# A change to a kernel

A Trainium2 kernel in raw Bass. Each change is traced through the code before it is run; then its result is given, and at the end why.

## The inputs

From the reference program:

~~~python
D_MODEL = 1024
BATCH = 1
SEQ = 512
DEPTH = 1
NSA_HEADS = 8
NSA_KV_GROUPS = 2
NSA_HEAD_DIM = 64
CMP_LEN = 32
CMP_STRIDE = 16
CMP_HIDDEN = 256
SEL_BLOCK = 64
SEL_TOPK = 16
WINDOW = 512
MLA_HEADS = 8
MLA_NOPE = 64
MLA_ROPE = 32
MLA_V = 64
MLA_Q_RANK = 384
MLA_KV_RANK = 256
ROPE_THETA = 10000.0
D_FF = 4 * D_MODEL
Q_BLOCK = 128
EPS = 1e-6
FORCE_BONUS = 1000.0
NSA_HG = NSA_HEADS // NSA_KV_GROUPS
NSA_Q_DIM = NSA_HEADS * NSA_HEAD_DIM
NSA_KV_DIM = NSA_KV_GROUPS * NSA_HEAD_DIM
IN_SPLITS = (NSA_Q_DIM, NSA_KV_DIM, NSA_KV_DIM, NSA_KV_DIM, NSA_KV_DIM, NSA_KV_DIM, NSA_KV_DIM,
             3 * NSA_HEADS, MLA_Q_RANK, MLA_KV_RANK, MLA_ROPE, D_MODEL, D_MODEL)
IN_DIM = sum(IN_SPLITS)
MIX_WIDTH = D_MODEL
M_HEADS = 4
M_HEAD_DIM = (MIX_WIDTH // 2) // M_HEADS
M_WIDTH = M_HEADS * M_HEAD_DIM
CONV_WIDTH = 4
CHUNK = 64
D_HEADS = 4
D_HEAD_DIM = (MIX_WIDTH // 2) // (2 * D_HEADS)
D_WIDTH = D_HEADS * 2 * D_HEAD_DIM
P_HEADS = 8
N_KEYS = 128
P_TOPK = 16
def setup_inputs(seed=0):
    out = dict(first_inputs(seed))
    for name, value in second_inputs(seed + 1).items():
        if name != "x":
            out[name + "_2"] = value
    return out
def setup_inputs(seed=0):
    import zlib
    import numpy as np
    out = dict(_drawn_inputs(seed))
    spreads = {}
    factors = {'b_ada': 3.286,
     'g_mix': 4.855,
     'pe_ck': 8.0,
     'w_ck1': 2.669,
     'pe_cv': 6.224,
     'g_cq': 8.0,
     'g_ckv': 8.0,
     'ada_b_2': 3.416,
     'norm1_g_2': 8.0,
     'conv_b_2': 25.184,
     'mlstm_norm_g_2': 8.0,
     'lambda_q1_2': 3.866,
     'lambda_k1_2': 3.61,
     'lambda_q2_2': 4.738,
     'lambda_k2_2': 4.072,
     'diff_norm_g_2': 8.0,
     'norm2_g_2': 8.0,
     'peer_w_query_2': 3.432,
     'peer_sub_keys_2': 3.425,
     'peer_u_2': 3.867,
     'peer_v_2': 3.453,
     'final_g_2': 8.416}
    for name, (base, spread) in spreads.items():
        noise = np.random.default_rng([zlib.crc32(name.encode()), seed]).standard_normal(out[name].shape)
        drawn = base * np.exp(spread * noise) if base else spread * noise
        out[name] = __import__('jax').numpy.asarray(drawn.astype(out[name].dtype))
    for name, factor in factors.items():
        out[name] = (out[name] * factor).astype(out[name].dtype)
    return out
~~~

## The kernel

This version passes the check below. Parts that the changes do not touch are left out, as marked.

~~~python
from contextlib import ExitStack
import numpy as np
import concourse.bass as bass
from concourse import mybir
ALU = mybir.AluOpType
ACT = mybir.ActivationFunctionType
AXX = mybir.AxisListType.X
F32 = mybir.dt.float32
U32 = mybir.dt.uint32
P = 128
D = 1024
S = 512
T = S // P
KD = D // P
FF = 4 * D
EPS = 1e-6
BIG = 1e30
NH, NG, HG, DH = 8, 2, 4, 64
NC = S // 16 - 1
# ... lines 20 to 22 left out
MH = 4
PH, PK, NKEY = 8, 16, 128
NEXP = NKEY * NKEY
# ... lines 26 to 37 stand in the diff
_b = _m = _e = 0
for _name, _blocks in STREAM:
    BLOCK0[_name], MM0[_name], EV0[_name] = _b, _m, _e
# ... lines 41 to 44 left out
PARAMS = [("c", 8), ("b_ada", 48), ("g_mix", 8), ("g_mlp", 8), ("g_cq", 3), ("g_ckv", 2), ("c2", 8),
          ("ada_b2", 48), ("n1g", 8), ("n2g", 8), ("convw", 32), ("convb", 8), ("mng", 4), ("dng", 1),
          ("ck2", 128), ("cv2", 128), ("pek", 16), ("pev", 16), ("gb_i", 1), ("gb_f", 1), ("g_final", 8), ("lam", 256)]
PCOL, _o = {}, 0
for _n, _w in PARAMS:
    PCOL[_n] = _o
    _o += _w
NPRM = _o
CONSTS = [("ident", 128), ("mask", 512), ("rope", 512), ("sel", 512), ("iota", 16)]
# ... lines 54 to 57 left out
NCST = _o
NORMS = [("x", 8), ("cq", 3), ("ckv", 2), ("mid", 8), ("fin", 8), ("n1", 8), ("n2", 8)]
# ... lines 60 to 63 left out
def build(nc, ap, out):
    with ExitStack() as ctx:
        def sb(name, shape, dt=F32):
            return ctx.enter_context(nc.sbuf_tensor(name, shape, dt))
        def sem(name):
            return ctx.enter_context(nc.semaphore(name))
        PS = ctx.enter_context(nc.psum_tensor("PS", [P, 8, 512], F32))
        ring = [sb(f"ring{i}", [P, BLK]) for i in range(2)]
        xT = sb("xT", [P, KD, S])
        hT = sb("hT", [P, KD, S])
        prm = sb("prm", [P, NPRM])
        cst = sb("cst", [P, NCST])
        ones = sb("ones", [P, P])
# ... lines 77 to 82 stand in the diff
        arena = sb("arena", [P, ARENA])
        def area(kib, *dims, parts=P):
            n = int(np.prod(dims))
            o = int(kib * 256)
            assert o + n <= ARENA, (kib, dims)
            a = arena[0:parts, o:o + n]
            if len(dims) == 2:
                return a.rearrange("p (a b) -> p a b", a=dims[0])
            if len(dims) == 3:
                return a.rearrange("p (a b c) -> p a b c", a=dims[0], b=dims[1])
            return a
        def prow(name, a=0, b=None, rows=slice(0, P)):
            w = dict(PARAMS)[name]
            return prm[rows, PCOL[name] + a:PCOL[name] + (w if b is None else b)]
        def const(name, rows=slice(0, P)):
            return cst[rows, CCOL[name]:CCOL[name] + dict(CONSTS)[name]]
        ident = const("ident")
# ... lines 100 to 105 left out
        alibi = area(72, 8, S)
        biasc = area(88, T, 8, NC)
# ... lines 108 to 111 left out
        probT = area(116, 2, S)
        otok = area(120, S)
        otmp = area(122, S)
# ... lines 115 to 121 stand in the diff
        aT = area(0, 32, S)
        rbuf = area(64, 2, S)
        uT = area(0, 8, S + 3)
# ... lines 125 to 133 left out
        catT = hT
        pq = area(0, 16, S)
# ... lines 136 to 160 left out
        def small(a, n, rows=slice(0, P)):
            return smalls[rows, a:a + n]
        hid = small(0, 124)
        hb = small(124, 2)
        kcT = small(126, NC)
# ... lines 166 to 176 left out
        ssf = small(84, 4)
        loaded = sem("loaded")
        ready = sem("constants_ready")
# ... lines 180 to 185 stand in the diff
        nrm_sq, nrm_mm, nrm_ms, nrm_rt, nrm_h = (sem(n) for n in ("nrm_sq", "nrm_mm", "nrm_ms", "nrm_rt", "nrm_h"))
        stored = sem("stored")
        class Own:
# ... lines 189 to 200 left out
        def fence(eng, name):
            k = fences[name] = fences.get(name, 0) + 1
            eng.drain().then_inc(stage_done, 1)
            eng.wait_ge(stage_done, 3 * k)
        def tile(i):
            return slice(i * P, (i + 1) * P)
        def bank(b, n=512, rows=slice(0, P)):
            return PS[rows, b, 0:n]
        def block_arrived(pe, n):
            pe.wait_ge(w_loaded[n % 2], 16 * (n // 2 + 1))
        def norm_act(act, name, src, n, dst=None, shift=None):
            b, k = NORM0[name]
            for c in range(n):
                if b + c >= 2:
                    act.wait_ge(nrm_mm, b + c - 1)
                act.activation(sq[:, c % 2, :], src(c), ACT.Square).then_inc(nrm_sq, 1)
            act.wait_ge(nrm_ms, k + 1)
            act.activation(rstd[:, :], rstd[:, :], ACT.Sqrt).then_inc(nrm_rt, 1)
            if shift is not None:
                for c in range(n):
                    act.wait_ge(nrm_h, b + c + 1)
                    act.activation(dst(c), dst(c), ACT.Identity, bias=shift(c))
        def norm_pe(pe, name, n):
# ... lines 224 to 226 left out
            for c in range(n):
                pe.wait_ge(nrm_sq, b + c + 1)
                pe.matmul(bank(7), ones[:, :], sq[:, c % 2, :], start=(c == 0), stop=(c == n - 1)).then_inc(nrm_mm, 1)
        def norm_dve(dve, own, name, src, n, dst, gain):
# ... lines 231 to 234 left out
            dve.tensor_scalar(rstd[:, :], bank(7), 1.0 / (n * P), EPS, ALU.mult, ALU.add).then_inc(nrm_ms, 1)
            dve.wait_ge(nrm_rt, k + 1)
            own(dve.reciprocal(rstd[:, :], rstd[:, :]))
# ... lines 238 to 256 stand in the diff
            o = bank(j % 2, n) if dst is None else dst
            for a, (l, r) in enumerate(zip(lhs, rhs)):
                ins = pe.matmul(o, l, r, start=(a == 0), stop=(a == len(lhs) - 1))
            ins.then_inc(mm_done, 1)
        def layer_pe(pe, name, nblk, kc, act_in):
            per = BLK // kc // P
            for n in range(nblk):
                g = BLOCK0[name] + n
                block_arrived(pe, g)
                w = ring[g % 2][:, :].rearrange("p (k m) -> p k m", k=kc)
                for m in range(per):
                    chunk_pe(pe, name, n * per + m, [w[:, k, m * P:(m + 1) * P] for k in range(kc)],
                             [act_in(k) for k in range(kc)])
        def layer_pe_loop(pe, name, nblk, kc, act_in):
            per = BLK // kc // P
            with pe.Fori(0, nblk // 2) as i:
                for s in range(2):
                    pe.wait_ge(w_loaded[s], i * 16 + 16 * (BLOCK0[name] // 2 + 1))
                    w = ring[s][:, :].rearrange("p (k m) -> p k m", k=kc)
                    for m in range(per):
                        j = s * per + m
                        pe.wait_ge(evac, i * (2 * per) + EV0[name] + j - 1)
                        for k in range(kc):
                            ins = pe.matmul(bank(j % 2), w[:, k, m * P:(m + 1) * P], act_in(k),
                                            start=(k == 0), stop=(k == kc - 1))
                        ins.then_inc(mm_done, 1)
# ... lines 283 to 395 left out
        def softmax_unit(t, q, k, bias, scale, v, o, rsum):
            n = (t + 1) * P
            return dict(
# ... lines 399 to 402 left out
                exp=lambda act, b: act.activation(prob[:, b, 0:n], sneg[:, b, 0:n], ACT.Exp, scale=-1.0,
                                                  bias=nmx[:, b:b + 1], accum_out=rsum),
# ... lines 405 to 498 left out
        def nsa_finish(dve, own, t):
# ... lines 500 to 509 left out
            dve.tensor_tensor(otok, otok, otmp, ALU.add).then_inc(nsa.tok_ready, 1)
# ... lines 511 to 516 left out
        def head_ms(dve, own, att):
            own(dve.tensor_tensor(otmp, otok, otok, ALU.mult))
            own(dve.tensor_reduce(ss4[:, 0:4], heads(otmp, MH), AXX, ALU.add))
            dve.tensor_scalar(ss4[:, 0:4], ss4[:, 0:4], 1.0 / P, EPS, ALU.mult, ALU.add).then_inc(att.ms_ready, 1)
# ... lines 521 to 560 left out
        c_stk, c_mm, c_pe, c_hid, c_out = (sem(n) for n in ("cmp_stacked", "cmp_hidden", "cmp_bias", "cmp_silu", "cmp_out"))
# ... lines 562 to 569 left out
        silu_c = sem("silu_c")
# ... lines 571 to 580 left out
        block = ctx.enter_context(nc.Block())
        @block.sync
        def _(sp):
            for n in range(NBLK):
                if n >= 2:
                    sp.wait_ge(mm_done, MM_THROUGH[n - 2])
                sp.dma_start(ring[n % 2][:, :], ap["wstream"][n]).then_inc(w_loaded[n % 2], 16)
            for t in range(T):
                sp.wait_ge(fin_ok, t + 1)
                sp.dma_start(out[t * P:(t + 1) * P, :], acc[:, 0, :]).then_inc(stored, 16)
# ... lines 591 to 600 stand in the diff
                g = BLOCK0[name] + n
                block_arrived(pe, g)
# ... lines 603 to 608 stand in the diff
            fence(pe, "pe")
            norm_pe(pe, "cq", 3)
            norm_pe(pe, "ckv", 2)
            pe.wait_ge(g_sig, 1)
            for t in range(T):
                ins = pe.transpose(PS[:, 6, 24 * t:24 * t + 24], sq[0:24, 0, tile(t)], ident[0:24, 0:24])
            ins.then_inc(g_turn, 1)
            fence(pe, "pe")
            block_arrived(pe, BLOCK0["uq"])
            w = ring[BLOCK0["uq"] % 2][:, 0:3 * D].rearrange("p (k m) -> p k m", k=3)
            for h in range(NH):
                chunk_pe(pe, "uq", h, [w[:, k, tile(h)] for k in range(3)], [cqT[:, k, :] for k in range(3)])
            block_arrived(pe, BLOCK0["ukv"])
            w = ring[BLOCK0["ukv"] % 2][:, 0:2 * D].rearrange("p (k m) -> p k m", k=2)
            for c in range(4):
                chunk_pe(pe, "uq", 8 + c, [w[:, k, tile(c)] for k in range(2)], [ckvT[:, k, :] for k in range(2)])
            for t in range(T):
                chunk_pe(pe, "uq", 12 + t, [ckvT[:, k, tile(t)] for k in range(2)], [w[:, k, 512:1024] for k in range(2)])
            fence(pe, "pe")
            for r in range(2):
# ... lines 629 to 645 stand in the diff
                    for g in range(NG):
                        for hc in range(2):
                            ins = pe.matmul(PS[g * DH:(g + 1) * DH, 0, 128:128 + NC], prow("ck2", hc * DH, (hc + 1) * DH),
                                            hid[:, hc * 62 + g * NC:hc * 62 + (g + 1) * NC], start=(hc == 0), stop=(hc == 1))
                    ins.then_inc(c_mm, 1)
                else:
                    for g in range(NG):
                        for hc in range(2):
                            ins = pe.matmul(PS[0:NC, 1, 128 + g * DH:128 + (g + 1) * DH],
                                            hid[:, hc * 62 + g * NC:hc * 62 + (g + 1) * NC],
                                            prow("cv2", hc * DH, (hc + 1) * DH), start=(hc == 0), stop=(hc == 1))
                    ins.then_inc(c_mm, 1)
            fence(pe, "pe")
            nsa.pe(pe)
# ... lines 660 to 667 stand in the diff
            w = ring[BLOCK0["om"] % 2][:, :].rearrange("p (k m) -> p k m", k=4)
            for m in range(8):
                chunk_pe(pe, "on", 8 + m, [w[:, k, tile(m)] for k in range(4)], [omT[:, k, :] for k in range(4)])
            fence(pe, "pe")
            layer_pe(pe, "out1", 2, KD, lambda k: yT[:, k, :])
# ... lines 673 to 675 left out
            layer_pe_loop(pe, "fc1", 8, KD, lambda k: hT[:, k, :])
            fence(pe, "pe")
            layer_pe_loop(pe, "fc2", 8, 32, lambda k: aT[:, k, :])
            fence(pe, "pe")
# ... lines 680 to 687 stand in the diff
                g = BLOCK0[name] + n
                block_arrived(pe, g)
                w = ring[g % 2][:, :].rearrange("p (k m) -> p k m", k=KD)
                if n < 5:
                    for m in range(4):
                        chunk_pe(pe, name, 4 * n + m, [w[:, k, tile(m)] for k in range(KD)], [hT[:, k, :] for k in range(KD)])
                elif n == 5:
                    chunk_pe(pe, name, 20, [w[:, k, 0:P] for k in range(KD)], [hT[:, k, :] for k in range(KD)])
                else:
                    for t in range(T):
                        chunk_pe(pe, name, 21 + 4 * (n - 6) + t, [hT[:, k, tile(t)] for k in range(KD)],
# ... lines 699 to 701 left out
            for h in range(MH):
                ins = pe.matmul(PS[:, h, :], const("sel", slice(0, 4))[:, tile(h)], grow[0:4, 4, :], start=True, stop=True)
            ins.then_inc(gr_pe, 1)
            pe.wait_ge(gr_act, 3)
            for t in range(T):
                pe.transpose(PS[:, 4, 8 * t:8 * t + 4], grow[0:4, 6, tile(t)], ident[0:4, 0:4])
                ins = pe.transpose(PS[:, 4, 8 * t + 4:8 * t + 8], grow[0:4, 7, tile(t)], ident[0:4, 0:4])
# ... lines 709 to 714 left out
            layer_pe(pe, "out2", 2, KD, lambda k: catT[:, k, :])
            fence(pe, "pe")
            norm_pe(pe, "n2", KD)
            fence(pe, "pe")
            layer_pe_loop(pe, "pq", 4, KD, lambda k: hT[:, k, :])
            fence(pe, "pe")
            for b in range(16):
                src = xT if b < 8 else hT
                t, half = (b % 8) // 2, b % 2
                if b >= 4:
                    pe.wait_ge(tt_ev, b - 3)
                for c in range(4):
# ... lines 727 to 733 stand in the diff
            block_arrived(pe, BLOCK0["sk"])
            w = ring[BLOCK0["sk"] % 2][:, 0:16 * NKEY].rearrange("p (c n) -> p c n", c=16)
            for t in range(T):
                if t > 0:
                    pe.wait_ge(pk_ev, t)
                for c in range(16):
                    ins = pe.matmul(PS[:, c // 4, tile(c % 4)], pq[:, c, tile(t)], w[:, c, :], start=True, stop=True)
                ins.then_inc(mm_done, 1)
# ... lines 742 to 751 stand in the diff
            for j in range(18):
                act.wait_ge(mm_done, MM0[n] + j + 1)
                if j < 14:
                    act.activation(zT[:, j, :], bank(j % 2), ACT.Copy).then_inc(evac, 1)
                else:
                    act.activation(vtok[:, j - 14, :], bank(j % 2, 256), ACT.Copy).then_inc(evac, 1)
            fence(act, "act")
            norm_act(act, "cq", lambda c: zT[:, 8 + c, :], 3)
            norm_act(act, "ckv", lambda c: zT[:, 11 + c, :], 2)
# ... lines 761 to 766 left out
            for r in range(2):
                act.wait_ge(c_pe, 1 + r)
                act.wait_ge(c_mm, r) if r else None
                for hc in range(2):
                    act.activation(hid[:, hc * 62:(hc + 1) * 62], PS[:, 2 * r + hc, 0:2 * NC], ACT.Silu,
                                   bias=hb[:, hc:hc + 1]).then_inc(c_hid, 1)
# ... lines 773 to 777 left out
            with act.Fori(0, 2) as i:
                for j in range(8):
                    act.wait_ge(mm_done, i * 8 + (MM0["gab"] + j + 1))
                    act.activation(gT[:, bass.ds(i * 8 + j, 1), :].rearrange("p a n -> p (a n)"), bank(j % 2),
# ... lines 782 to 785 left out
            norm_act(act, "mid", lambda c: xT[:, c, :], KD, lambda c: hT[:, c, :], lambda c: modc[:, 24 + c:25 + c])
            fence(act, "act")
            with act.Fori(0, 4) as i:
                for j in range(8):
                    act.wait_ge(evac, i * 8 + (EV0["fc1"] + j + 1))
                    act.activation(aT[:, bass.ds(i * 8 + j, 1), :].rearrange("p a n -> p (a n)"), rbuf[:, j % 2, :],
                                   ACT.Square).then_inc(fc_sq, 1)
            fence(act, "act")
# ... lines 794 to 801 stand in the diff
                act.wait_ge(mm_done, MM0[n] + j + 1)
                if j < 8:
                    ins = act.activation(uT[:, j, 3:S + 3], bank(j % 2), ACT.Copy)
                elif j < 12:
                    ins = act.activation(mo[:, j - 8, :], bank(j % 2), ACT.Sigmoid)
                elif j < 20:
                    ins = act.activation(dqk[:, j - 12, :], bank(j % 2), ACT.Copy)
                elif j == 20:
                    ins = act.activation(zG, bank(j % 2), ACT.Copy)
                elif j < 25:
                    ins = act.activation(mv[:, j - 21, :], bank(j % 2), ACT.Copy)
                else:
                    ins = act.activation(dv[:, j - 25, :], bank(j % 2), ACT.Copy)
                ins.then_inc(evac, 1)
            for c in range(8):
                act.wait_ge(cv_sum, c + 1)
                act.activation(qk2[:, c, :], qk2[:, c, :], ACT.Silu, bias=prow("convb", c, c + 1))
# ... lines 819 to 821 left out
            act.activation(grow[32:36, 1, :], grow[32:36, 1, :], ACT.Ln, bias=1.0).then_inc(gr_act, 1)
# ... lines 823 to 831 left out
            fence(act, "act")
            mls.act(act)
            fence(act, "act")
# ... lines 835 to 841 stand in the diff
                    act.wait_ge(mm_done, i * 8 + (MM0["pq"] + j + 1))
                    act.activation(pq[:, bass.ds(i * 8 + j, 1), :].rearrange("p a n -> p (a n)"), bank(j % 2),
                                   ACT.Copy).then_inc(evac, 1)
            fence(act, "act")
            for b in range(16):
                act.wait_ge(tt_pe, b + 1)
                dst = xtok if b < 8 else h2tok
                act.activation(dst[:, (b % 8) // 2, (b % 2) * 512:(b % 2 + 1) * 512], bank(b % 4), ACT.Copy).then_inc(tt_ev, 1)
            fence(act, "act")
            for t in range(T):
                act.wait_ge(mm_done, MM0["sk"] + t + 1)
# ... lines 853 to 864 left out
                act.wait_ge(fin_ms, t + 1)
                act.activation(ssf[:, 0:1], ssf[:, 0:1], ACT.Sqrt).then_inc(fin_rt, 1)
        @block.vector
# ... lines 868 to 879 stand in the diff
            fence(dve, "dve")
            rope_k, rope_s = slice(64, 96), slice(96, 128)
            def rotate(src, dst):
                own(dve.tensor_tensor(rt[rope_k, 0, :], src[rope_k, :], const("rope", rope_k), ALU.mult))
                own(dve.tensor_tensor(rt[rope_k, 1, :], src[rope_s, :], const("rope", rope_s), ALU.mult))
                return dve.tensor_tensor(dst, rt[rope_k, 0, :], rt[rope_k, 1, :], ALU.add)
            own(rotate(zT[:, 13, :], km[rope_k, 0, :]))
            own(dve.tensor_copy(km[rope_k, 1:8, :], km[rope_k, 0:1, :].to_broadcast([32, 7, S])))
            for j in range(16):
                dve.wait_ge(mm_done, MM0["uq"] + j + 1)
                b = bank(j % 2)
# ... lines 891 to 899 left out
            fence(dve, "dve")
            for r in range(2):
                src = zT[:, 6 + r, :]
# ... lines 903 to 925 stand in the diff
                if j < 8:
                    dve.tensor_tensor(yT[:, j, :], gT[:, j, :], bank(j % 2), ALU.mult).then_inc(evac, 1)
                else:
                    if j == 8:
                        dve.wait_ge(evac, EV0["on"] + 8)
                    if j >= 10:
                        dve.wait_ge(y_tmp, j - 9)
                    dve.tensor_tensor(ytmp[:, j % 2, :], gT[:, j, :], bank(j % 2), ALU.mult).then_inc(evac, 1)
# ... lines 934 to 945 stand in the diff
            norm_dve(dve, own, "mid", lambda c: xT[:, c, :], KD, lambda c: hT[:, c, :], lambda c: scl[:, c:c + 1])
            fence(dve, "dve")
            for j in range(2):
                dve.memset(rbuf[:, j, :], 0.0).then_inc(fc_sq, 1)
            dve.wait_ge(fc_sq, 2)
            with dve.Fori(0, 4) as i:
                for j in range(8):
                    dve.wait_ge(mm_done, i * 8 + (MM0["fc1"] + j + 1))
# ... lines 954 to 965 stand in the diff
            own(dve.memset(uT[:, :, 0:3], 0.0))
            for c in range(8):
                dve.wait_ge(evac, EV0["in2"] + c + 1)
                for j in range(4):
                    wj = prow("convw", 4 * c + j, 4 * c + j + 1)
                    src = uT[:, c, j:j + S]
                    if j == 0:
                        own(dve.tensor_scalar(qk2[:, c, :], src, wj, None, ALU.mult))
                    else:
                        ins = dve.scalar_tensor_tensor(out=qk2[:, c, :], in0=src, scalar=wj, in1=qk2[:, c, :],
                                                       op0=ALU.mult, op1=ALU.add)
# ... lines 977 to 980 left out
            f = slice(32, 36)
            own(dve.tensor_scalar(grow[f, 0, :], zG[f, :], prow("gb_f", rows=f), None, ALU.add))
# ... lines 983 to 989 left out
            own(dve.tensor_tensor_scan(grow[r4, 2, :], grow[r4, 1, :], grow[r4, 0, :], 0.0, ALU.mult, ALU.add))
            own(dve.scalar_tensor_tensor(out=grow[r4, 4, :], in0=zG[r4, :], scalar=prow("gb_i", rows=r4), in1=grow[r4, 2, :],
                                         op0=ALU.add, op1=ALU.subtract))
            own(dve.memset(grow[r4, 1, :], 0.0))
            own(dve.tensor_tensor_scan(grow[r4, 5, :], grow[r4, 4, :], grow[r4, 1, :], 0.0, ALU.max, ALU.add))
            dve.tensor_tensor(grow[r4, 3, :], grow[r4, 2, :], grow[r4, 5, :], ALU.add).then_inc(gr, 1)
            for a in range(2):
                own(dve.tensor_tensor_reduce(otmp[:, 0:64], prow("lam", 128 * a, 128 * a + 64), prow("lam", 128 * a + 64, 128 * a + 128),
                                             1.0, 0.0, ALU.mult, ALU.add, lamc[:, a:a + 1]))
# ... lines 999 to 1001 left out
            own(dve.tensor_scalar(lamc[:, 4:5], lamc[:, 6:7], 0.2, None, ALU.add))
            dve.wait_ge(gr_act, 4)
            for h in range(MH):
                own(dve.tensor_tensor(abcm[:, h, :].rearrange("p (t s) -> p t s", t=T), abc[:, h, :].rearrange("p (t s) -> p t s", t=T),
                                      mask[:, 3 * P:].unsqueeze(1).to_broadcast([P, T, P]), ALU.add))
            fence(dve, "dve")
            mls.dve(dve, own)
# ... lines 1009 to 1017 stand in the diff
            fence(dve, "dve")
            fence(dve, "dve")
            def top16(src, src2, val, idx):
                own(dve.max(val[:, 0:8], src))
                own(dve.max_index(idx[:, 0:8], val[:, 0:8], src))
                own(dve.match_replace(src2, val[:, 0:8], src, -3e38))
                own(dve.max(val[:, 8:16], src2))
                own(dve.max_index(idx[:, 8:16], val[:, 8:16], src2))
            for t in range(T):
# ... lines 1027 to 1031 left out
                for h in range(PH):
                    own(dve.tensor_tensor(cand[:, h, :].rearrange("p (a b) -> p a b", a=PK),
                                          tkv[:, 2 * h, :].unsqueeze(2).to_broadcast([P, PK, PK]),
                                          tkv[:, 2 * h + 1, :].unsqueeze(1).to_broadcast([P, PK, PK]), ALU.add))
# ... lines 1036 to 1054 left out
                dve.tensor_tensor(g3, f3, f3[:, :, 0:1].to_broadcast([P, PH, PK]), ALU.subtract).then_inc(pk_mx, 1)
# ... lines 1056 to 1058 left out
                dve.tensor_tensor(g3, g3, sm8[:, 1, :].unsqueeze(2).to_broadcast([P, PH, PK]), ALU.mult).then_inc(top_done, 1)
# ... lines 1060 to 1063 left out
            for t in range(T):
                base = 2 * t * NI
                with dve.Fori(0, NI) as i:
                    for j in range(GRP):
# ... lines 1068 to 1070 left out
                        dve.tensor_tensor_reduce(ubuf[:, j, :], ubuf[:, j, :], h2tok[:, t, :], 1.0, 0.0,
                                                 ALU.mult, ALU.add, dots8[:, j:j + 1]).then_inc(u_used, 1)
# ... lines 1073 to 1080 left out
                with dve.Fori(0, NI) as i:
# ... lines 1082 to 1084 left out
                    for j in range(GRP):
# ... lines 1086 to 1088 left out
                        dve.scalar_tensor_tensor(out=acc[:, j % 2, :], in0=ubuf[:, j, :], scalar=w8[:, j:j + 1],
                                                 in1=acc[:, j % 2, :], op0=ALU.mult, op1=ALU.add).then_inc(u_used, 1)
# ... lines 1091 to 1094 left out
                own(dve.tensor_tensor(a0, a0, a1, ALU.add))
                own(dve.tensor_tensor(a0, a0, g2row, ALU.mult))
                own(dve.tensor_tensor(a0, a0, x, ALU.add))
                own(dve.tensor_tensor_reduce(a1, a0, a0, 1.0, 0.0, ALU.mult, ALU.add, ssf[:, 1:2]))
                dve.tensor_scalar(ssf[:, 0:1], ssf[:, 1:2], 1.0 / D, EPS, ALU.mult, ALU.add).then_inc(fin_ms, 1)
                dve.wait_ge(fin_rt, t + 1)
                own(dve.reciprocal(ssf[:, 2:3], ssf[:, 0:1]))
                dve.scalar_tensor_tensor(out=a0, in0=a0, scalar=ssf[:, 2:3], in1=fgrow, op0=ALU.mult, op1=ALU.mult)\
# ... lines 1103 to 1108 stand in the diff
                t, table = ph // 2, ap["peer_u"] if ph % 2 == 0 else ap["peer_v"]
                with pool.Fori(0, NI) as i:
                    for half in range(2):
# ... lines 1112 to 1117 left out
                        for j in range(a, b):
                            pool.indirect_dma_start(ubuf[:, j, :], None, table,
                                                    bass.IndirectOffsetOnAxis(ap=idx8[:, j:j + 1], axis=0))\
                                .then_inc(u_land[j], 16)
def lay_out(inp):
    f32 = np.float32
    w = {k: np.asarray(v) for k, v in inp.items()}
# ... lines 1125 to 1127 left out
    def block(m, k):
        b = np.zeros((P, BLK), f32)
        b[:, :k * m.shape[1]] = kparts(m, k).reshape(P, -1)
        return b
    def blocks(m, k, width):
        return [block(m[:, i:i + width], k) for i in range(0, m.shape[1], width)]
    def swap(m):
        return np.concatenate([m[:, 16:32], m[:, 0:16]], axis=1)
    wi = w["w_in"]
    q, kc, vc, ks, vs, kw, vw, zg, qd, kvd, kr, ga, gb = np.split(
        wi, np.cumsum([512, 128, 128, 128, 128, 128, 128, 24, 384, 256, 32, D]).tolist(), axis=1)
    qch = [q[:, h * DH:(h + 1) * DH] for c in range(HG) for h in (c, HG + c)]
    in1 = np.concatenate(qch + [ks, kw, kc, vc, qd, kvd, zg, np.zeros((D, 40), f32), kr, swap(kr), vs, vw], axis=1)
    uq = w["w_uq"]
    uqh = []
    for h in range(8):
        m = uq[:, h * 96:(h + 1) * 96]
        uqh += [m, swap(m[:, 64:96])]
    mq, mk, mv, mo, mi, mf, dq, dk, dv = np.split(
# ... lines 1147 to 1161 stand in the diff
    def cols(v):
        return v.reshape(-1, P).T
    def rows(v, at):
        a = np.zeros((P, 1), f32)
        a[at:at + len(v), 0] = v
        return a
    lam = np.concatenate([w["lambda_q1_2"], w["lambda_k1_2"], w["lambda_q2_2"], w["lambda_k2_2"]])
    params = dict(
        c=cols(w["c"]), b_ada=cols(w["b_ada"]), g_mix=cols(w["g_mix"]), g_mlp=cols(w["g_mlp"]), g_cq=cols(w["g_cq"]),
        g_ckv=cols(w["g_ckv"]), c2=cols(w["c_2"]), ada_b2=cols(w["ada_b_2"]), n1g=cols(w["norm1_g_2"]),
        n2g=cols(w["norm2_g_2"]), convw=w["conv_w_2"].reshape(4, 8, P).transpose(2, 1, 0).reshape(P, 32),
        convb=cols(w["conv_b_2"]), mng=cols(w["mlstm_norm_g_2"]), dng=cols(w["diff_norm_g_2"]),
        ck2=kparts(w["w_ck2"], 2).reshape(P, 128), cv2=kparts(w["w_cv2"], 2).reshape(P, 128),
        pek=w["pe_ck"].reshape(16, P).T, pev=w["pe_cv"].reshape(16, P).T,
# ... lines 1176 to 1182 stand in the diff
def shape_tables():
    f32 = np.float32
    p = np.arange(P)[:, None]
    back = p - (np.arange(S)[None, :] - (S - P))
    mask = np.where(back >= 0, 0.0, -BIG)
    slope = 2.0 ** -(np.arange(NH) + 1.0)
    alibi = np.where(back[:, None, :] >= 0, -8.0 * slope[None, :, None] * back[:, None, :], -BIG)
    t = np.arange(T)[None, :, None] * P + p[:, :, None]
    far = t - (np.arange(NC) * CMP_STRIDE + CMP_END0)[None, None, :]
    biasc = np.where(far[:, :, None, :] >= 0, -8.0 * slope[None, None, :, None] * far[:, :, None, :], -BIG)
    inv = (f32(10000.0) ** (-np.arange(16, dtype=f32) / f32(16))).astype(f32)
    ang = (np.arange(S, dtype=f32)[None, :] * inv[:, None]).astype(f32)
    rope = np.zeros((P, S))
    rope[64:80], rope[80:96] = np.cos(ang), np.cos(ang)
    rope[96:112], rope[112:128] = -np.sin(ang), np.sin(ang)
    sel = np.zeros((P, S))
# ... lines 1199 to 1213 left out
~~~

## The check

Each version is built for the chip and then run in the instruction-level simulator with its race detector on. The run must end, and the outputs must be finite and agree with the reference within bounds. A version can fail by a data race, a semaphore race, a deadlock, NaN or inf, wrong values, a read of memory that it has not written, or a refusal by the build. The simulator fills memory that was never written with NaN and refuses most reads of bytes that still belong to an earlier tile.

## Change 1, to the kernel above

~~~diff
--- before.py
+++ after.py
@@ -26,12 +26,11 @@
 NSLOT = PH * PK
 GRP = 8
 BLK = 4096
+MLA_FENCE = 7
 STREAM = [
-    ("ada_a", [(1, 0)] * 4), ("in1", [(4, 4)] * 3 + [(6, 6)]), ("uq", [(8, 8)]), ("ukv", [(8, 8)]),
-    ("ck", [(1, 0)]), ("cv", [(1, 0)]), ("gab", [(4, 4)] * 4), ("ada_b", [(1, 0)] * 8),
-    ("on", [(8, 8)]), ("om", [(8, 8)]), ("out1", [(4, 4)] * 2), ("fc1", [(4, 4)] * 8),
-    ("fc2", [(1, 1)] * 8), ("ada_c", [(1, 0)] * 12),
-    ("in2", [(4, 4)] * 5 + [(1, 1)] + [(4, 4)] * 2), ("out2", [(4, 4)] * 2), ("pq", [(4, 4)] * 4),
+    ("in1", [(4, 4)] * 3 + [(6, 6)]), ("uq", [(8, 8)]), ("ukv", [(8, 8)]),
+    ("ck", [(1, 0)]), ("cv", [(1, 0)]), ("gab", [(4, 4)] * 4), ("on", [(8, 8)]), ("om", [(8, 8)]), ("out1", [(4, 4)] * 2), ("fc1", [(4, 4)] * 8),
+    ("fc2", [(1, 1)] * 8), ("in2", [(4, 4)] * 5 + [(1, 1)] + [(4, 4)] * 2), ("out2", [(4, 4)] * 2), ("pq", [(4, 4)] * 4),
     ("sk", [(T, 0)]),
 ]
 BLOCK0, MM0, EV0, MM_THROUGH = {}, {}, {}, []
@@ -77,6 +76,7 @@
         sq = sb("sq", [P, 2, S])
         rstd = sb("rstd", [P, S])
         modc = sb("modc", [P, 48])
+        modc2 = sb("modc2", [P, 48])
         scl = sb("scl", [P, 16])
         smalls = sb("smalls", [P, 512])
         ARENA = 32100
@@ -115,7 +115,9 @@
         cqT = area(108, 3, S)
         ckvT = area(114, 2, S)
         rt = area(118, 2, S)
-        stk = [area(108, 2, S), area(112, 2, S)]
+        stk = [area(108, 3, S), area(114, 3, S)]
+        adaw = [area(32, BLK), area(48, BLK)]
+        adas = area(64, 2, S)
         gT = area(0, 16, S)
         yT = area(32, 8, S)
         ytmp = area(48, 2, S)
@@ -180,6 +182,9 @@
         w_loaded = [sem("w_loaded0"), sem("w_loaded1")]
         mm_done = sem("mm_done")
         evac = sem("evac")
+        tables = sem("tables_loaded")
+        ada_loaded = [sem("ada_loaded0"), sem("ada_loaded1")]
+        ada_summed, ada_taken = sem("ada_summed"), sem("ada_taken")
         stage_done = sem("stage_done")
         act_own = sem("act_own")
         dve_own = sem("dve_own")
@@ -238,19 +243,28 @@
             for c in range(n):
                 dve.scalar_tensor_tensor(out=dst(c), in0=src(c), scalar=gain(c), in1=rstd[:, :],
                                          op0=ALU.mult, op1=ALU.mult).then_inc(nrm_h, 1)
-        def ada_pe(pe, name, nblk, col0, vec):
-            for n in range(nblk):
-                block_arrived(pe, BLOCK0[name] + n)
-                w = ring[(BLOCK0[name] + n) % 2][:, :].rearrange("p (k m) -> p k m", k=KD)
-                for m in range(4):
-                    for k in range(KD):
-                        ins = pe.matmul(PS[:, 6, col0 + 4 * n + m:col0 + 4 * n + m + 1], w[:, k, m * P:(m + 1) * P],
-                                        vec(k), start=(k == 0), stop=(k == KD - 1))
-                ins.then_inc(mm_done, 1)
-        def ada_dve(dve, own, name, nblk, col0, bias):
-            dve.wait_ge(mm_done, MM0[name] + nblk)
-            c = slice(col0, col0 + 4 * nblk)
-            own(dve.tensor_tensor(modc[:, c], PS[:, 6, c], bias[:, c], ALU.add))
+        def ada_sum(dve, own, n, vec):
+            dve.wait_ge(ada_loaded[n % 2], 16 * (n // 2 + 1))
+            if n >= 2:
+                dve.wait_ge(ada_taken, n - 1)
+            w = adaw[n % 2].rearrange("p (k m) -> p k m", k=KD)
+            own(dve.tensor_scalar(adas[:, n % 2, :], w[:, 0, :], vec(0), None, ALU.mult))
+            for k in range(1, KD):
+                ins = dve.scalar_tensor_tensor(out=adas[:, n % 2, :], in0=w[:, k, :], scalar=vec(k), in1=adas[:, n % 2, :],
+                                               op0=ALU.mult, op1=ALU.add)
+                if k < KD - 1:
+                    own(ins)
+            ins.then_inc(ada_summed, 1)
+        def ada_take(pe, n):
+            pe.wait_ge(ada_summed, n + 1)
+            for m in range(4):
+                ins = pe.matmul(PS[:, 6, 4 * n + m:4 * n + m + 1], adas[:, n % 2, tile(m)], ones[:, 0:1],
+                                start=True, stop=True)
+            ins.then_inc(ada_taken, 1)
+        def ada_bias(dve, own, dst, n0, n1, bias):
+            dve.wait_ge(ada_taken, n1)
+            c = slice(4 * n0 % 48, 4 * n0 % 48 + 4 * (n1 - n0))
+            own(dve.tensor_tensor(dst[:, c], PS[:, 6, 4 * n0:4 * n1], bias[:, c], ALU.add))
         def chunk_pe(pe, name, j, lhs, rhs, dst=None, n=512):
             if j >= 2:
                 pe.wait_ge(evac, EV0[name] + j - 1)
@@ -591,10 +605,11 @@
             sp.wait_ge(stored, 16 * T)
         @block.tensor
         def _(pe):
-            pe.wait_ge(loaded, 80)
+            pe.wait_ge(loaded, 48)
             pe.wait_ge(ready, 1)
             norm_pe(pe, "x", KD)
-            ada_pe(pe, "ada_a", 4, 0, lambda k: prow("c", k, k + 1))
+            for n in range(4):
+                ada_take(pe, n)
             fence(pe, "pe")
             name = "in1"
             for n in range(4):
@@ -603,6 +618,8 @@
                 w = ring[g % 2][:, :].rearrange("p (k m) -> p k m", k=KD)
                 for m in range(4 if n < 3 else 2):
                     chunk_pe(pe, name, 4 * n + m, [w[:, k, tile(m)] for k in range(KD)], [hT[:, k, :] for k in range(KD)])
+                    if 4 * n + m >= 6:
+                        ada_take(pe, 4 + 4 * n + m - 6)
             for t in range(T):
                 chunk_pe(pe, name, 14 + t, [hT[:, k, tile(t)] for k in range(KD)],
                          [w[:, k, 256:512] for k in range(KD)], n=256)
@@ -629,17 +646,13 @@
                 n = BLOCK0["ck"] + r
                 block_arrived(pe, n)
                 w = ring[n % 2][:, :].rearrange("p (l m) -> p l m", l=16)
-                pev = prow("pek" if r == 0 else "pev")
                 if r == 0:
-                    pe.wait_ge(c_stk, 8)
+                    pe.wait_ge(c_stk, 10)
                 for hc in range(2):
                     for l in range(16):
                         rhs = stk[r][:, :, 2 * l:2 * l + 16 * (NC - 1) + 1:16]
-                        pe.matmul(PS[:, 2 * r + hc, 0:2 * NC].rearrange("p (g j) -> p g j", g=2), w[:, l, tile(hc)], rhs,
-                                  start=(l == 0), stop=(l == 15))
-                    for l in range(16):
-                        ins = pe.matmul(PS[:, 4 + 2 * r + hc, 0:1], w[:, l, tile(hc)], pev[:, l:l + 1],
-                                        start=(l == 0), stop=(l == 15))
+                        ins = pe.matmul(PS[:, 2 * r + hc, 0:3 * NC].rearrange("p (g j) -> p g j", g=3), w[:, l, tile(hc)],
+                                        rhs, start=(l == 0), stop=(l == 15))
                 ins.then_inc(mm_done, 1)
                 pe.wait_ge(c_hid, 2 * r + 2)
                 if r == 0:
@@ -660,8 +673,14 @@
             fence(pe, "pe")
             mla.pe(pe)
             fence(pe, "pe")
-            layer_pe_loop(pe, "gab", 4, KD, lambda k: hT[:, k, :])
-            ada_pe(pe, "ada_b", 8, 16, lambda k: prow("c", k, k + 1))
+            for n in range(4):
+                g = BLOCK0["gab"] + n
+                block_arrived(pe, g)
+                w = ring[g % 2][:, :].rearrange("p (k m) -> p k m", k=KD)
+                for m in range(4):
+                    chunk_pe(pe, "gab", 4 * n + m, [w[:, k, tile(m)] for k in range(KD)], [hT[:, k, :] for k in range(KD)])
+                    if 4 * n + m >= 4:
+                        ada_take(pe, 12 + 4 * n + m - 4)
             fence(pe, "pe")
             layer_pe(pe, "on", 1, 4, lambda k: onT[:, k, :])
             block_arrived(pe, BLOCK0["om"])
@@ -680,8 +699,6 @@
             norm_pe(pe, "fin", KD)
             fence(pe, "pe")
             norm_pe(pe, "n1", KD)
-            pe.wait_ge(silu_c, 1)
-            ada_pe(pe, "ada_c", 12, 0, lambda k: scl[:, 8 + k:9 + k])
             fence(pe, "pe")
             name = "in2"
             for n in range(8):
@@ -727,7 +744,7 @@
                     ins = pe.transpose(PS[:, b % 4, tile(c)], src[:, 4 * half + c, tile(t)], ident)
                 ins.then_inc(tt_pe, 1)
             for k in range(KD):
-                ins = pe.matmul(PS[:, 4 + k // 4, tile(k % 4)], modc[:, 40 + k:41 + k].to_broadcast([P, P]), ident,
+                ins = pe.matmul(PS[:, 4 + k // 4, tile(k % 4)], modc2[:, 40 + k:41 + k].to_broadcast([P, P]), ident,
                                 start=True, stop=True)
             ins.then_inc(g2_pe, 1)
             fence(pe, "pe")
@@ -742,10 +759,12 @@
         @block.scalar
         def _(act):
             own = Own(act, act_own)
-            for dst, src in ((prm[:, :], ap["params"]), (cst[:, :], ap["consts"]), (xT[:, :, :], ap["xT"]),
-                             (alibi, ap["alibi"]), (biasc, ap["biasc"])):
+            for dst, src in ((prm[:, :], ap["params"]), (xT[:, :, :], ap["xT"]), (cst[:, :], ap["consts"])):
                 act.dma_start(dst, src).then_inc(loaded, 16)
-            act.wait_ge(loaded, 80)
+            for dst, src in ((alibi, ap["alibi"]), (biasc, ap["biasc"])):
+                act.dma_start(dst, src).then_inc(tables, 16)
+            act.wait_ge(loaded, 48)
+            act.activation(scl[:, 8:16], prow("c2"), ACT.Silu).then_inc(silu_c, 1)
             norm_act(act, "x", lambda c: xT[:, c, :], KD, lambda c: hT[:, c, :], lambda c: modc[:, c:c + 1])
             fence(act, "act")
             n = "in1"
@@ -794,8 +813,7 @@
             fence(act, "act")
             norm_act(act, "fin", lambda c: xT[:, c, :], KD)
             fence(act, "act")
-            act.activation(scl[:, 8:16], prow("c2"), ACT.Silu).then_inc(silu_c, 1)
-            norm_act(act, "n1", lambda c: xT[:, c, :], KD, lambda c: hT[:, c, :], lambda c: modc[:, c:c + 1])
+            norm_act(act, "n1", lambda c: xT[:, c, :], KD, lambda c: hT[:, c, :], lambda c: modc2[:, c:c + 1])
             fence(act, "act")
             n = "in2"
             for j in range(29):
@@ -835,7 +853,7 @@
             dif.act(act)
             fence(act, "act")
             fence(act, "act")
-            norm_act(act, "n2", lambda c: xT[:, c, :], KD, lambda c: hT[:, c, :], lambda c: modc[:, 24 + c:25 + c])
+            norm_act(act, "n2", lambda c: xT[:, c, :], KD, lambda c: hT[:, c, :], lambda c: modc2[:, 24 + c:25 + c])
             fence(act, "act")
             with act.Fori(0, 2) as i:
                 for j in range(8):
@@ -868,12 +886,17 @@
         def _(dve):
             own = Own(dve, dve_own)
             dve.memset(ones[:, :], 1.0).then_inc(ready, 1)
-            dve.wait_ge(loaded, 80)
-            ada_dve(dve, own, "ada_a", 4, 0, prow("b_ada"))
+            dve.wait_ge(loaded, 48)
+            for n in range(4):
+                ada_sum(dve, own, n, lambda k: prow("c", k, k + 1))
+            ada_bias(dve, own, modc, 0, 4, prow("b_ada"))
             own(dve.scalar_tensor_tensor(out=scl[:, 0:8], in0=modc[:, 8:16], scalar=1.0, in1=prow("g_mix"),
                                          op0=ALU.add, op1=ALU.mult))
             norm_dve(dve, own, "x", lambda c: xT[:, c, :], KD, lambda c: hT[:, c, :], lambda c: scl[:, c:c + 1])
             fence(dve, "dve")
+            for n in range(4, 12):
+                ada_sum(dve, own, n, lambda k: prow("c", k, k + 1))
+            ada_bias(dve, own, modc, 4, 12, prow("b_ada"))
             fence(dve, "dve")
             norm_dve(dve, own, "cq", lambda c: zT[:, 8 + c, :], 3, lambda c: cqT[:, c, :], lambda c: prow("g_cq", c, c + 1))
             norm_dve(dve, own, "ckv", lambda c: zT[:, 11 + c, :], 2, lambda c: ckvT[:, c, :], lambda c: prow("g_ckv", c, c + 1))
@@ -903,23 +926,28 @@
                 for g in range(NG):
                     dve.tensor_copy(stk[r][0:64, g, :], src[g * DH:(g + 1) * DH, :]).then_inc(c_stk, 1)
                     dve.tensor_copy(stk[r][64:128, g, 0:S - 1], src[g * DH:(g + 1) * DH, 1:S]).then_inc(c_stk, 1)
+                own(dve.memset(stk[r][:, 2, :], 0.0))
+                dve.tensor_copy(stk[r][:, 2, 0:32:2], prow("pek" if r == 0 else "pev")).then_inc(c_stk, 1)
             for r in range(2):
                 dve.wait_ge(mm_done, MM0["ck"] + r + 1)
                 if r:
                     dve.wait_ge(c_hid, 2)
-                dve.tensor_copy(hb[:, 0:1], PS[:, 4 + 2 * r, 0:1])
-                dve.tensor_copy(hb[:, 1:2], PS[:, 5 + 2 * r, 0:1]).then_inc(c_pe, 1)
+                dve.tensor_copy(hb, PS[:, 2 * r:2 * r + 2, 2 * NC]).then_inc(c_pe, 1)
                 dve.wait_ge(c_mm, r + 1)
                 if r == 0:
                     own(dve.tensor_copy(kcT, PS[:, 0, 128:128 + NC]))
                 else:
                     own(dve.tensor_copy(vcm[0:NC, :], PS[0:NC, 1, 128:256]))
             fence(dve, "dve")
+            dve.wait_ge(tables, 32)
             nsa.dve(dve, own)
             fence(dve, "dve")
             mla.dve(dve, own)
             fence(dve, "dve")
-            ada_dve(dve, own, "ada_b", 8, 16, prow("b_ada"))
+            dve.wait_ge(silu_c, 1)
+            for n in range(12, 24):
+                ada_sum(dve, own, n, lambda k: scl[:, 8 + k:9 + k])
+            ada_bias(dve, own, modc2, 12, 24, prow("ada_b2"))
             fence(dve, "dve")
             for j in range(16):
                 dve.wait_ge(mm_done, MM0["on"] + j + 1)
@@ -934,12 +962,12 @@
                     dve.wait_ge(evac, EV0["on"] + j + 1)
                     dve.tensor_tensor(yT[:, j - 8, :], yT[:, j - 8, :], ytmp[:, j % 2, :], ALU.add).then_inc(y_tmp, 1)
             fence(dve, "dve")
-            def residual(name, gcol):
+            def residual(name, mod, gcol):
                 for j in range(8):
                     dve.wait_ge(mm_done, MM0[name] + j + 1)
-                    dve.scalar_tensor_tensor(out=xT[:, j, :], in0=bank(j % 2), scalar=modc[:, gcol + j:gcol + j + 1],
+                    dve.scalar_tensor_tensor(out=xT[:, j, :], in0=bank(j % 2), scalar=mod[:, gcol + j:gcol + j + 1],
                                              in1=xT[:, j, :], op0=ALU.mult, op1=ALU.add).then_inc(evac, 1)
-            residual("out1", 16)
+            residual("out1", modc, 16)
             fence(dve, "dve")
             own(dve.scalar_tensor_tensor(out=scl[:, 0:8], in0=modc[:, 32:40], scalar=1.0, in1=prow("g_mlp"),
                                          op0=ALU.add, op1=ALU.mult))
@@ -954,12 +982,11 @@
                     dve.wait_ge(fc_sq, i * 8 + (j + 1))
                     dve.tensor_scalar(rbuf[:, j % 2, :], bank(j % 2), 0.0, None, ALU.max).then_inc(evac, 1)
             fence(dve, "dve")
-            residual("fc2", 40)
+            residual("fc2", modc, 40)
             fence(dve, "dve")
             norm_dve(dve, own, "fin", lambda c: xT[:, c, :], KD, lambda c: xT[:, c, :], lambda c: prow("g_final", c, c + 1))
             fence(dve, "dve")
-            ada_dve(dve, own, "ada_c", 12, 0, prow("ada_b2"))
-            own(dve.scalar_tensor_tensor(out=scl[:, 0:8], in0=modc[:, 8:16], scalar=1.0, in1=prow("n1g"),
+            own(dve.scalar_tensor_tensor(out=scl[:, 0:8], in0=modc2[:, 8:16], scalar=1.0, in1=prow("n1g"),
                                          op0=ALU.add, op1=ALU.mult))
             norm_dve(dve, own, "n1", lambda c: xT[:, c, :], KD, lambda c: hT[:, c, :], lambda c: scl[:, c:c + 1])
             fence(dve, "dve")
@@ -1009,9 +1036,9 @@
             fence(dve, "dve")
             dif.dve(dve, own)
             fence(dve, "dve")
-            residual("out2", 16)
-            fence(dve, "dve")
-            own(dve.scalar_tensor_tensor(out=scl[:, 0:8], in0=modc[:, 32:40], scalar=1.0, in1=prow("n2g"),
+            residual("out2", modc2, 16)
+            fence(dve, "dve")
+            own(dve.scalar_tensor_tensor(out=scl[:, 0:8], in0=modc2[:, 32:40], scalar=1.0, in1=prow("n2g"),
                                          op0=ALU.add, op1=ALU.mult))
             norm_dve(dve, own, "n2", lambda c: xT[:, c, :], KD, lambda c: hT[:, c, :], lambda c: scl[:, c:c + 1])
             fence(dve, "dve")
@@ -1103,6 +1130,12 @@
                    .then_inc(fin_ok, 1)
         @block.gpsimd
         def _(pool):
+            for n in range(24):
+                if n == 12:
+                    pool.wait_ge(stage_done, 3 * MLA_FENCE)
+                if n >= 2:
+                    pool.wait_ge(ada_summed, n - 1)
+                pool.dma_start(adaw[n % 2], ap["ada"][n]).then_inc(ada_loaded[n % 2], 16)
             NI = NSLOT // GRP
             pool.wait_ge(top_done, T)
             for ph in range(2 * T):
@@ -1147,15 +1180,14 @@
         w["w_in_2"], np.cumsum([512, 512, 512, 512, 4, 4, 512, 512]).tolist(), axis=1)
     gates = np.concatenate([mi, np.zeros((D, 28), f32), mf, np.zeros((D, 476), f32)], axis=1)
     keys = w["peer_sub_keys_2"].transpose(3, 0, 1, 2).reshape(P, 16 * NKEY)
-    ada = blocks(w["w_ada"], KD, 512)
+    ada = blocks(w["w_ada"], KD, 512) + blocks(w["ada_w_2"], KD, 512)
     stream = (
-        ada[:4] + blocks(in1, KD, 512) + [block(np.concatenate(uqh, axis=1), 3)]
+        blocks(in1, KD, 512) + [block(np.concatenate(uqh, axis=1), 3)]
         + [block(np.concatenate([w["w_uk"], w["w_uv"]], axis=1), 2)]
         + [block(w["w_ck1"], 16), block(w["w_cv1"], 16)]
-        + blocks(np.concatenate([ga, gb], axis=1), KD, 512) + ada[4:]
+        + blocks(np.concatenate([ga, gb], axis=1), KD, 512)
         + [block(w["w_o_nsa"], 4), block(w["w_o_mla"], 4)] + blocks(w["w_out"], KD, 512)
         + blocks(w["w_fc1"], KD, 512) + blocks(w["w_fc2"], 32, P)
-        + blocks(w["ada_w_2"], KD, 512)
         + [block(m, KD) for m in (mq, mk, mo, dq, dk, gates, mv, dv)] + blocks(w["w_out_2"], KD, 512)
         + blocks(w["peer_w_query_2"], KD, 512) + [np.concatenate([keys, np.zeros((P, BLK - 16 * NKEY), f32)], axis=1)])
     assert len(stream) == NBLK
@@ -1176,7 +1208,7 @@
         gb_i=rows(w["mlstm_gate_b_2"][:4], 0), gb_f=rows(w["mlstm_gate_b_2"][4:], 32),
         g_final=cols(w["g_final"]), lam=np.broadcast_to(lam, (P, 256)))
     return {
-        "wstream": np.stack(stream), "params": np.concatenate([params[n] for n, _ in PARAMS], axis=1),
+        "wstream": np.stack(stream), "ada": np.stack(ada), "params": np.concatenate([params[n] for n, _ in PARAMS], axis=1),
         "xT": w["x"].T.reshape(KD, P, S).transpose(1, 0, 2), "fgrow": np.broadcast_to(w["final_g_2"], (P, D)),
         "peer_u": w["peer_u_2"], "peer_v": w["peer_v_2"],
     }
~~~

### Trace

1. The diff, in order.
- STREAM loses ada_a, ada_b and ada_c, and MLA_FENCE = 7 appears. BLOCK0, MM0 and MM_THROUGH shift.
- `modc2` is added. `stk` grows to 3 slots (108 to 114 and 114 to 120 KiB). `adaw` takes 32 to 48 and 48 to 64, `adas` 64 to 68.
- Five semaphores are added: tables, ada_loaded0 and 1, ada_summed, ada_taken.
- `ada_pe`/`ada_dve` become `ada_sum` (DVE), `ada_take` (PE, bank 6) and `ada_bias`.
- PE: `loaded` drops to 48; takes are placed in the x, in1 and gab stages; compression gets a third rhs group; gab is unrolled; ada_c is removed; modc2 feeds g2.
- ACT: loads are split and the silu moves to the top. DVE: sums, `stk` slot 2, `hb`, the `tables` wait, and `residual` with a `mod` argument. Pool: 24 loads. Layout: "ada" is its own tensor.

2. Stream counts. in1 4, uq 1, ukv 1, ck 1, cv 1 puts gab at block 8. Then on 12, om 13, out1 14, fc1 16, fc2 24, in2 32, out2 40, pq 42, sk 46, for 47 in all. The new `stream` list gives 4+1+1+2+4+2+2+8+8+8+2+4+1 = 47, so the assert holds. `layer_pe_loop` takes ring[s] for block parity, so it needs even starts: 16, 24 and 42 are even. Each removed block takes both its count and its `then_inc(mm_done, 1)`.

3. Does the pipeline of loads wrap safely? Load n waits `ada_summed >= n - 1`, which means sum n-2 has ended. For n=2 that is 1, sum 0. For n=13 it is 12, sum 11. Within a sum each multiply but the last goes through `own`, and the last carries ada_summed, so all reads of adaw[n%2] are over. DVE waits `16 * (n // 2 + 1)` on a semaphore per slot: n=0 16, n=13 112, n=23 192. Only one load per slot is in flight, since the next needs the sum that waited for the previous. This satisfies the Trainium skill's DMA rule of one semaphore per in-flight buffer.

4. `adas`: sum n>=2 waits `ada_taken >= n - 1`, so take n-2 has read that half. Take n waits ada_summed n+1. The matmul has lhsT [128,128] and rhs `ones[:, 0:1]`, giving the sum over partitions in column 4n+m. Before that, DVE forms the sum over k. The split contraction is complete. `ones` precedes it through `ready`.

5. Deadlock in the x stage? DVE's sum 2 waits take 0, and PE issues take 0 only after `norm_pe(x)`. That norm's printed waits are on nrm_sq from ACT, whose squares wait on nrm_mm from PE. DVE is not needed until nrm_ms, which follows the sums. The loop is open. in1 takes occur at j = 6..13, giving 4..11; gab takes at j = 4..15 give 12..23. Both match DVE's ranges, and ACT's evacuations do not depend on DVE there.

6. Is fence 7 the end of MLA? PE fences: x 1, in1 2, cq/ckv/gates 3, uq 4, compression 5, nsa 6, mla 7. DVE gives the same: norm x 1, sums 2, norms 3, uq 4, compression 5, nsa 6, mla 7. No engine passes a fence early, so 21 can only mean all three reached the seventh. Pool's loads 12 and on start then, and DVE's sum 12 follows the same fence.

7. Arena overlaps. gT is 0 to 32, alibi 72 to 88, biasc from 88; all lie outside 32 to 68. yT (32 to 48) and ytmp (48 to 52) are written in the on stage, after DVE's fence 8, when ada_taken is 24. The addresses of zT, vtok, onT and omT are in left-out lines, so nothing is decided on them; since yT and ytmp must spare omT, it cannot be in 32 to 52. `stk[1]` covers ckvT and part of rt, but both are last read before the uq fence; probT and otok come in nsa, after the compression fence.

8. PSUM bank 6. Columns reach 4*23+4 = 96. ada_bias(4, 12) reads 16:48 into modc 16:48; (12, 24) reads 48:96 into modc2 0:48, since 4*12 % 48 = 0. DVE reads after ada_taken reaches n1, when PE's next bank 6 use is behind a fence. The gate transposes into bank 6 columns 0:96 come after fence 2; take 12 comes after fence 7. Each matmul of a take is a lone start matmul, so clearing the bank's bits costs no partial sum.

9. Compression. The rhs index tops out at 2*15 + 480 = 510, so the unwritten element 511 stays unread. Slot 2 is memset under `own`, then columns 0:32:2 get pe; group 2, j=0 reads 2l, which is pe column l. The result is at column 2*NC = 62 of banks 2r and 2r+1. c_stk counts 5 per r, 10 in all. `PS[:, 2 * r:2 * r + 2, 2 * NC]` is [P,2], matching hb. Could DVE and ACT collide on these banks? ACT waits c_pe 1+r, raised by that copy, so the accesses are ordered. PE's bank 0 write at 128 waits c_hid 2, later still. For r=1 DVE reads banks 2 and 3 after mm_done; PE next writes bank 1 after c_hid 4. The bank rule in the Trainium skill's PSUM page holds.

10. Split loads. Three DMAs total 48 and are waited for in full. alibi and biasc use `tables`, with DVE waiting 32 before nsa. Whether ACT or PE reads them directly is in left-out lines; the printed ACT exp takes sneg and nmx. scl[:, 8:16] is written by ACT after params arrive and read by DVE after silu_c; DVE's other scl writes are columns 0:8. The old PE wait on silu_c went with its only reader there.

11. modc2 uses: shift 0:8, scale 8:16, gate 16:24, then 24, 32 and 40. Every printed second-layer reader is switched, and modc still serves out1, mid and fc2.

12. Space in bytes: ring 32768, xT and hT 32768, prm 748*4 = 2992, cst 1680*4 = 6720, ones 512, sq 4096, rstd 2048, modc and modc2 384, scl 64, smalls 2048, arena 128400. The sum is 212800. The Trainium skill gives about 208 KiB usable, 212992. The margin is small, well under 192 even before the 32-byte rounding. It fits on the printed tensors, though any hidden small ones make it tight.

13. Weighing. No fault was followed to a failure. The riskiest new access is Pool's reload of 32 to 64 KiB while MLA data could be live; `pool.wait_ge(stage_done, 3 * MLA_FENCE)` closes it with the right count. Residual doubt lies in the small margin and hidden arena lines. The forecast is a pass.

Verdict before the run: it passes the check (chance of passing: 86 in 100).

### Result

The version passed the check.

## Why change 1 passed

A near version failed with a data race:

~~~text
RaceCondition: Single-core race (core 0)
WRITE(arena) without proper synchronization with prior op READ(arena) which is PE instruction #818, but this WRITE is only synchronized with PE instructions through #817. The current op is SDMA packets on SWDGE queue 0 (qPoolDynamic) engines 0,1,2,3,4,5,6,7,8,9,10,11,12,13,14,15 (#12 on engine 0).
Prior Instruction I-1349 :  PE Matmult wait:S[stage_done]>=18 out=[dt.float32@PS_set:[[4096, 128], [1, 128]]] in=[dt.float32@arena_set+12288:[[32100, 96], [1, 128]], dt.float32@arena_set+8192:[[32100, 96], [1, 128]]] start_tensor_calc=True stop_tensor_calc=True tile_size=(128, 128) tile_position=(0, 0)  update:S[mla_scored]++1
[cut]
~~~

From that version to this one:

~~~diff
--- before.py
+++ after.py
@@ -27,5 +27,5 @@
 GRP = 8
 BLK = 4096
-MLA_FENCE = 6
+MLA_FENCE = 7
 STREAM = [
     ("in1", [(4, 4)] * 3 + [(6, 6)]), ("uq", [(8, 8)]), ("ukv", [(8, 8)]),
~~~

The version holds because Pool issues loads 12 to 23 into the `adaw` buffers only after the MLA stage. `adaw = [area(32, BLK), area(48, BLK)]` starts at arena elements 32*256 = 8192 and 48*256 = 12288. Load 12 also waits `ada_summed >= 11` and load 13 `>= 12`. Both are met as soon as the first 12 sums have ended, in the second stage, so they say nothing about MLA. Only `pool.wait_ge(stage_done, 3 * MLA_FENCE)` does. Each engine raises `stage_done` once per fence and waits 3*k, so 21 means that all three have finished the stage with `mla.pe` and `mla.dve`.

The near version waited 18, the value at which that stage begins. Its message shows this: PE instruction #818 (I-1349) waits `S[stage_done]>=18`, updates `mla_scored`, and reads `arena_set+12288` and `arena_set+8192`, exactly the two buffer starts. The SWDGE write was ordered only through #817. The message as shown names the arena but not the write's offset in it, so the load is likely 12 or 13. One count moved from 6 to 7 removes the race.

The rule comes from the message: a DMA write into bytes an engine reads must be ordered after that read. The Trainium skill likewise says that engines run in parallel unless a semaphore orders them.

The trace in hindsight. The forecast was right. Step 6 decided it: PE and DVE fences were counted to seven, with MLA ending at the seventh, so 21 is the right value. Step 13 named that same access and its line. The MLA operand addresses are in left-out lines, so the trace could not see that they lie at 32 and 48 KiB; the message shows it, and the fence makes it harmless. Steps 7, 10 and 12 also rested on unseen lines: other arena addresses, other readers of `alibi` and `biasc`, and hidden tensors beside a recounted 212800 bytes of about 208 KiB. The pass settles these for the build and the simulator, not for a chip.

To carry over. When a prefetch into a reused arena region is gated by a count of stage fences, count the fences on each engine and check that the number is the one that ends the last stage reading that region; the value that starts that stage is one fence too few.
